# Chunked delta-rule and pooling mixer, then a top-4 expert layer

A Trainium2 kernel in raw Bass, and a series of changes to it. Each change is traced through the code, then its result is given.

The kernel takes 256 tokens of width 1024 through a normalised mixer, whose chunked head work follows the list `ORDER`, and then through 32 gated experts with `TOP_K = 4`. The large input and output projections split each fp32 operand into a rounded part and a remainder, and TensorE accumulates high-by-high, low-by-high and high-by-low products in PSUM. The tensor `rounded` is declared over the same SBUF bytes as the last four units of `ring`, as `hT`, `wring` and `wout`, and as part of `mo`, so a view such as `wout_lo` lies on top of the values it is computed from. Expert weights stream through a ring of 16 slots that the sync queue fills, paced by `unit_used` and `unit_landed`. Each engine has its own instruction list, and explicit semaphores order accesses between engines and between dependent instructions of one engine.

## The inputs

The reference program's inputs, by name, type and shape:

~~~text
x: float32 [1, 256, 1024]
g_mix: float32 [1, 1024]
w_in: float32 [1, 1024, 4624]
conv_w: float32 [1, 4, 1536]
a_log: float32 [1, 8]
dt_bias: float32 [1, 8]
dn_norm: float32 [1, 64]
w_up_a: float32 [1, 512, 1024]
pool_w: float32 [1, 4, 128, 128]
pool_scale: float32 [1, 512]
w_up_b: float32 [1, 512, 1024]
w_out: float32 [1, 1024, 1024]
g_ffn: float32 [1, 1024]
w_router: float32 [1, 1024, 32]
b_router: float32 [1, 32]
w_gate_up: float32 [1, 32, 1024, 2048]
b_gate_up: float32 [1, 32, 2048]
w_down: float32 [1, 32, 1024, 1024]
b_down: float32 [1, 32, 1024]
g_final: float32 [1024]
~~~

## The kernel

This version passes the check below. Parts that the changes do not touch are left out, as marked.

~~~python
from contextlib import ExitStack
import concourse.bass as bass
import numpy as np
from concourse import mybir
F32 = mybir.dt.float32
F32R = mybir.dt.float32r
I32 = mybir.dt.int32
ALU = mybir.AluOpType
ACT = mybir.ActivationFunctionType
AX = mybir.AxisListType
P = 128
D = 1024
L = 256
TT = L // P
KD = D // P
HEADS, HD = 8, 64
HP = HEADS // 2
C = 64
NCH = L // C
SLOTS = HP * NCH
HALF = SLOTS // 2
DN = HEADS * HD
TAPS = 4
POOLS = (2, 4, 8, 16)
UPAD = 16
E = 32
TOP_K = 4
F = D
LIMIT, ALPHA = 7.0, 1.702
EPS = 1e-6
CAP = 64
ROUNDS = L // CAP
UNIT = 2 * D
GU_UNITS = KD
WD_UNITS = F // P // 2
UNITS = GU_UNITS + WD_UNITS
RING = 16
BATCH = 4
GROUP = 4
assert GROUP * UNITS % RING == 0 and E % GROUP == 0
LEVELS = (2, 4, 8, 16, 32)
# ... lines 42 to 48 left out
NCONST = _at
# ... lines 50 to 54 left out
NPARAM = _at
MARK, GONE = -3.2e38, -3.3e38
# ... lines 57 to 62 left out
    def put(name, value):
        a, w = CONSTS[name]
        t[:, a:a + w] = value
# ... lines 66 to 87 left out
GROUPS = ([("k", K0), ("k", K0 + 256), ("q", Q0), ("q", Q0 + 256), ("v", V0), ("v", V0 + 256),
           ("u", U0), ("u", U0 + 256)] + [("gb", GB0 + 256 * i) for i in range(4)]
          + [("z", Z0), ("z", Z0 + 256)] + [("ga", GA0 + 256 * i) for i in range(4)])
W_SLOTS = 4
POOL_GROUPS = 8
WUSE = ([("in", g) for g in range(len(GROUPS))] + [("pool", 0), ("pool", 1)]
        + [("ub", i) for i in range(4)] + [("ua", i) for i in range(4)]
        + [("wo", i) for i in range(4)])
W_ON_DVE = ("ub", "ua", "wo")
def wuse(kind, i):
    n = WUSE.index((kind, i))
    dve = kind in W_ON_DVE
    return n, sum((k in W_ON_DVE) == dve for k, _ in WUSE[:n + 1])
JOBS = ([(n, h) for n in ("KT", "VT", "KK", "KQ", "AT") for h in (0, 1)]
# ... lines 102 to 108 left out
JOB = {j: n for n, j in enumerate(JOBS)}
def schedule():
# ... lines 111 to 113 left out
    def jobs(*names):
        order.extend(("job",) + n for n in names)
    def filler(count=1):
        order.extend(b for b in [next(blocks, None) for _ in range(count)] if b)
    filler()
    order.append(("qsum",))
    filler(2)
    order.append(("qspread",))
    filler(2)
    for name in ("KT", "VT", "KK"):
        jobs((name, 0), (name, 1))
        filler()
    jobs(("KQ", 0), ("KQ", 1), ("AT", 0), ("AT", 1))
    filler(2)
    for b in LEVELS:
        jobs((f"M{b}", 0), (f"M{b}", 1))
        filler()
        if b != LEVELS[-1]:
            jobs((f"TN{b}", 0), (f"TN{b}", 1))
        jobs((f"NT{b}", 0), (f"NT{b}", 1))
# ... lines 134 to 151 left out
ORDER = schedule()
def on_act(job):
    return job[0][0:2] in ("KT", "VT", "AT", "TN", "NT", "WT", "U", "O")
def act_number(job):
    return sum(on_act(j) for j in JOBS[:JOB[job] + 1])
def build_program(nc, x, consts, params, w_in, pool_w, w_up_a, w_up_b, w_out, w_router,
                  w_gate_up, b_gate_up, w_down, b_down, g_final, out):
    with ExitStack() as ctx:
        below = GU_UNITS * UNIT
        with nc.sbuf_tensor("below_rounded", [P, below], F32):
            with nc.sbuf_tensor("rounded", [P, WD_UNITS * UNIT + (2 + 4 + 8 + 2) * D], F32R) as rounded:
                pass
        place, used = {}, [-below]
        def sb(name, shape, dt=F32):
            place[name] = used[0]
            used[0] += -(-int(np.prod(shape[1:])) // 8) * 8
            return ctx.enter_context(nc.sbuf_tensor(name, shape, dt))
        def rounded_at(name, first, size):
            return rounded[:, place[name] + first:place[name] + first + size]
        def sem(name):
            return ctx.enter_context(nc.semaphore(name))
        ps = ctx.enter_context(nc.psum_tensor("ps", [P, 8, 512], F32))
        ring = sb("ring", [P, UNITS, UNIT])
        hT = sb("hT", [P, KD, L])
        wring = sb("wring", [P, 2, KD, 256])
        wout = sb("wout", [P, KD, D])
        mo = sb("mo", [P, 6144])
        cst = sb("cst", [P, NCONST])
        par = sb("par", [P, NPARAM])
        xs = sb("xs", [P, TT, D])
        gates = mo[:, 0:4096].rearrange("p (s k n) -> p s k n", s=2, k=KD)
        zT = mo[:, 4096:5120].rearrange("p (b n) -> p b n", b=HP)
        TTm = mo[:, 5120:6144].rearrange("p (s n) -> p s n", s=SLOTS)
        ub = sb("ub", [P, 2, 4, UPAD + L])
        wrt = sb("wrt", [P, KD, E])
        state = sb("state", [P, 3, HP, C])
        sm = sb("sm", [P, 512])
        flag = sb("flag", [1, 2], I32)
        scr = ring[:, 0:GU_UNITS, :].rearrange("p u n -> p (u n)")
        CP = 4 + L
# ... lines 192 to 196 left out
        def slots(at):
            return scr[:, at:at + SLOTS * C].rearrange("p (s n) -> p s n", s=SLOTS)
        Kb, kd, vtok, F1, F2, A, qkT, egr = (slots(o + i * SLOTS * C) for i in range(8))
        o += 8 * SLOTS * C
        LT = [slots(o), slots(0)]
        AT, N = slots(SLOTS * C), slots(2 * SLOTS * C)
        T, ktok = (wout[:, i].rearrange("p (s n) -> p s n", s=SLOTS) for i in range(2))
        def k_rows(a):
            return a.rearrange("p (k n) -> p k n", k=KD)
        wslot = [wring[:, 0], wring[:, 1]] + [k_rows(ring[:, GU_UNITS + u, :]) for u in (1, 3)]
        w_hi = [k_rows(rounded_at("wout", i * D, 2 * D)) for i in (2, 4)]
        w_lo = [k_rows(rounded_at(name, first, 2 * D)) for name, first in (
            ("wring", 0), ("wring", 2 * D), ("ring", (GU_UNITS + 1) * UNIT),
            ("ring", (GU_UNITS + 3) * UNIT))]
        hT_hi, hT_lo = k_rows(rounded_at("hT", 0, 2 * D)), k_rows(rounded_at("ring", GU_UNITS * UNIT, 2 * D))
        h_full = k_rows(ring[:, GU_UNITS + 2, :])
        wout_hi = k_rows(rounded_at("ring", GU_UNITS * UNIT, KD * D))
        wout_lo = k_rows(rounded_at("wout", 0, KD * D))
        mix_hi, mix_lo = hT_hi, k_rows(rounded_at("mo", 0, 2 * D))
        poolw = wout[:, 6, 0:4 * P].rearrange("p (g n) -> p g n", g=4)
        w_ba = k_rows(wout[:, 6, 4 * P:5 * P])
        WT, U = A, AT
        xn = cq.rearrange("p b n -> p (b n)")[:, 0:TT * D].rearrange("p (t n) -> p t n", t=TT)
        sq = TTm.rearrange("p s n -> p (s n)").rearrange("p (b n) -> p b n", b=HP)
        sg = zT[:, 0:2, :]
# ... lines 222 to 231 left out
        def unit_slot(u):
            s = u % RING
            return ring[:, s, :] if s < UNITS else late_slots[:, s - UNITS, :]
# ... lines 235 to 241 left out
        NPOS = ROUNDS * E + 1
# ... lines 243 to 252 left out
        def cc(name):
            a, w = CONSTS[name]
            return cst[:, a:a + w]
        def pp(name):
            a, w = PARAMS[name]
            return par[:, a:a + w]
# ... lines 259 to 266 left out
        ea = sm[:, 96:104]
        colG, colB, colL, eG, bEG, kdf, egl = (sm[:, 112 + 16 * i:128 + 16 * i] for i in range(7))
        x_landed = [sem(f"x_landed{t}") for t in range(TT)]
        tables_landed = sem("tables_landed")
        small_landed = sem("small_landed")
        w_landed = [sem(f"w_landed{s}") for s in range(W_SLOTS)]
        upa_landed, upb_landed = sem("upa_landed"), sem("upb_landed")
        wout_landed = [sem(f"wout_landed{h}") for h in range(2)]
        late_landed = sem("late_landed")
        out_landed = sem("out_landed")
        pads_zeroed = sem("pads_zeroed")
        ss_ready, var_sqrt, rstd_ready = sem("ss_ready"), sem("var_sqrt"), sem("rstd_ready")
        h_hi_ready, h_split = sem("h_hi_ready"), sem("h_split")
        w_hi_ready, w_lo_pool, w_lo_dve = sem("w_hi_ready"), sem("w_lo_pool"), sem("w_lo_dve")
        wout_hi_ready, wout_lo_pool, wout_lo_dve = sem("wout_hi_ready"), sem("wout_lo_pool"), sem("wout_lo_dve")
        wout_used = sem("wout_used")
        mix_hi_ready, mix_lo_ready = sem("mix_hi_ready"), sem("mix_lo_ready")
        xn_ready, xT_done, hT_ready = sem("xn_ready"), sem("xT_done"), sem("hT_ready")
        w_done, w_act, w_dve = sem("w_done"), sem("w_act"), sem("w_dve")
        conv_ready, sig_ready, silu_ready = sem("conv_ready"), sem("sig_ready"), sem("silu_ready")
        sq_ready, sumsq_done, norm_sqrt, normed = (sem("sq_ready"), sem("sumsq_done"),
                                                   sem("norm_sqrt"), sem("normed"))
# ... lines 289 to 293 left out
        dn_pe, dn_dve, dn_act = sem("dn_pe"), sem("dn_dve"), sem("dn_act")
        tok_scaled, lt_ready = sem("tok_scaled"), sem("lt_ready")
        base_ready, base_t_ready = sem("base_ready"), sem("base_t_ready")
        qg_ready, s_ready = sem("qg_ready"), sem("s_ready")
        z_ready, pooled_ready, pool_step = sem("z_ready"), sem("pooled_ready"), sem("pool_step")
        inv_ready, norms_spread, o_ready = sem("inv_ready"), sem("norms_spread"), sem("o_ready")
        mix_ready, x1_ready, xn2_ready = sem("mix_ready"), sem("x1_ready"), sem("xn2_ready")
        x2T_done, h2T_ready, logits_done = sem("x2T_done"), sem("h2T_ready"), sem("logits_done")
        soft_in, soft_exp, mask_ready, count_done, route_ready = (
            sem("soft_in"), sem("soft_exp"), sem("mask_ready"), sem("count_done"), sem("route_ready"))
        combT_done, combT_ready, zero_ready = sem("combT_done"), sem("combT_ready"), sem("zero_ready")
        flag_ready = sem("flag_ready")
        dve_step = sem("dve_step")
        act_step = sem("act_step")
        unit_landed = [sem(f"unit_landed{s}") for s in range(RING)]
        bias_landed = sem("bias_landed")
# ... lines 310 to 316 left out
        def bank_q(job):
            r = JOB[job] % 3
            return [ps[0:C, 2 + 2 * r, :], ps[C:P, 3 + 2 * r, :]]
        def after_job(eng, job):
            eng.wait_ge(dn_dve, JOB[job] + 1)
            if on_act(job):
                eng.wait_ge(dn_act, act_number(job))
        def flat_banks(first, n):
            return ps[:, first:first + 2, :].rearrange("p b m -> p (b m)").rearrange(
                "p (s n) -> p s n", n=n)
        def hslots(a, h):
            return a[:, h * HALF:(h + 1) * HALF, :]
        def bc(a, n):
            return a.unsqueeze(2).to_broadcast([a.shape[0], a.shape[1], n])
        def rep(a, m):
            return a.unsqueeze(1).to_broadcast([a.shape[0], m, a.shape[1]])
        def chunk(a, n):
            return a.rearrange("p (hp n) c -> p hp n c", hp=HP)[:, :, n, :]
        def low_part(eng, g, ready):
            for b in range(2):
                eng.wait_ge(w_hi_ready, 2 * g + b + 1)
                c = slice(b * P, (b + 1) * P)
                eng.tensor_tensor(w_lo[g % W_SLOTS][:, :, c], wslot[g % W_SLOTS][:, :, c],
                                  w_hi[g % 2][:, :, c].bitcast(F32), ALU.subtract).then_inc(ready, 1)
        def wout_low(eng, k, ready):
            eng.wait_ge(wout_hi_ready, k + 1)
            eng.tensor_tensor(wout_lo[:, k], wout[:, k], wout_hi[:, k].bitcast(F32), ALU.subtract).then_inc(ready, 1)
        block = ctx.enter_context(nc.Block())
        @block.sync
        def _(sp):
            for t in range(TT):
                sp.dma_start(xs[:, t], x[t * P:(t + 1) * P, :]).then_inc(x_landed[t], 16)
            sp.dma_start(cst[:], consts).then_inc(tables_landed, 16)
            sp.dma_start(par[:], params).then_inc(tables_landed, 16)
            w_rows = w_in.rearrange("(k p) n -> p k n", p=P)
            def load_group(g):
                if g >= W_SLOTS:
                    sp.wait_ge(w_done, wuse("in", g - W_SLOTS)[0] + 1)
                col = GROUPS[g][1]
                sp.dma_start(wslot[g % W_SLOTS], w_rows[:, :, col:col + 256]).then_inc(
                    w_landed[g % W_SLOTS], 16)
# ... lines 358 to 362 left out
            for g in range(2, len(GROUPS)):
                load_group(g)
                if g == len(GROUPS) - 1:
                    sp.wait_ge(w_done, wuse("in", g - 2)[0] + 1)
                    sp.dma_start(upb, w_up_b.rearrange("(k p) n -> p k n", p=P)).then_inc(upb_landed, 16)
            def load_unit(e, u, slot):
                if u < GU_UNITS:
                    ins = sp.dma_start(unit_slot(slot), w_gate_up[bass.ds(e, 1), u * P:(u + 1) * P, :].rearrange(
                        "a p n -> p (a n)"))
                else:
                    k = 2 * (u - GU_UNITS)
                    ins = sp.dma_start(
                        unit_slot(slot).rearrange("p (k n) -> p k n", k=2),
                        w_down[bass.ds(e, 1), k * P:(k + 2) * P, :].rearrange("a (k p) n -> p (a k) n", p=P))
                ins.then_inc(unit_landed[slot % RING], 16)
            def load_bias(e):
                sp.dma_start(b_gu, b_gate_up[bass.ds(e, 1), :]).then_inc(bias_landed, 16)
            sp.wait_ge(w_done, wuse("pool", 1)[0] + 1)
            for a in (0, 4):
                sp.dma_start(wout[:, a:a + 4], w_out.rearrange("(k p) n -> p k n", p=P)[
                    :, a:a + 4, :]).then_inc(wout_landed[a // 4], 16)
            sp.dma_start(upa, w_up_a.rearrange("(k p) n -> p k n", p=P)).then_inc(upa_landed, 16)
            sp.wait_ge(o_ready, HP)
            for u in range(GU_UNITS):
                load_unit(0, u, u)
            sp.wait_ge(w_done, wuse("ua", 3)[0] + 1)
            load_bias(0)
            sp.dma_start(b_dn, b_down).then_inc(late_landed, 16)
            sp.dma_start(gfin, g_final.to_broadcast([P, D])).then_inc(late_landed, 16)
            for u in range(RING - UNITS):
                sp.wait_ge(wout_used, u + 1)
                load_unit(1, u, UNITS + u)
            for u in range(GU_UNITS, UNITS):
                if u < UNITS - 1:
                    sp.wait_ge(wout_used, RING - UNITS + u - GU_UNITS + 1)
                else:
                    sp.wait_ge(w_done, wuse("wo", 3)[0] + 1)
                load_unit(0, u, u)
            def load_expert(g, m, e, first=0):
                for u in range(first, UNITS):
                    n = UNITS * m + u
                    if u == RING - UNITS:
                        sp.wait_ge(bias_used, GROUP * g + m)
                        load_bias(e)
                    sp.wait_ge(unit_used, GROUP * UNITS * g + n - RING + 1)
                    load_unit(e, u, n)
            load_expert(0, 1, 1, RING - UNITS)
# ... lines 410 to 427 left out
        def _(pe):
            def bank_free(kind, i):
                n = wuse(kind, i)[0]
                if n >= 2:
                    k2, i2 = WUSE[n - 2]
                    pe.wait_ge(w_dve if k2 in W_ON_DVE else w_act, wuse(k2, i2)[1])
                return n % 2
            def project(g, b):
                bank = bank_free("in", g)
                o_ = ps[:, bank, b * L:(b + 1) * L]
                hi, lo = w_hi[g % 2][:, :, b * P:(b + 1) * P], w_lo[g % W_SLOTS][:, :, b * P:(b + 1) * P]
                pe.wait_ge(w_hi_ready, 2 * g + b + 1)
                for k in range(KD):
                    pe.matmul(o_, hi[:, k], hT_hi[:, k, :], start=k == 0, stop=False)
                if g < POOL_GROUPS:
                    pe.wait_ge(w_lo_pool, 2 * g + b + 1)
                else:
                    pe.wait_ge(w_lo_dve, 2 * (g - POOL_GROUPS) + b + 1)
                for k in range(KD):
                    pe.matmul(o_, lo[:, k], hT_hi[:, k, :], start=False, stop=False)
                if (g, b) == (0, 0):
                    pe.wait_ge(h_split, 4)
                for k in range(KD):
                    mm = pe.matmul(o_, hi[:, k], hT_lo[:, k, :], start=False, stop=k == KD - 1)
                if b == 1:
                    mm.then_inc(w_done, 1)
# ... lines 454 to 530 left out
                pe.wait_ge(xn_ready, t + 1)
                for k in range(KD):
                    mm = pe.transpose(ps[:, 2 + 2 * t + k // 4, (k % 4) * P:(k % 4 + 1) * P],
                                      xn[:, t, k * P:(k + 1) * P], ident)
                    if k % 4 == 3:
                        mm.then_inc(xT_done, 1)
            pe.wait_ge(h_hi_ready, 4)
            def group(g):
                project(g, 0)
                project(g, 1)
            def sums_of_squares(i):
                pe.wait_ge(sq_ready, i + 1)
                if i:
# ... lines 544 to 599 left out
            for what, *which in ORDER:
# ... lines 601 to 604 left out
                elif what == "pool":
# ... lines 606 to 608 left out
                    for g in (2 * i, 2 * i + 1):
                        mm = pe.matmul(ps[:, bank, (g % 2) * L:(g % 2 + 1) * L], poolw[:, g],
                                       ub[:, 0, g, UPAD:], start=True, stop=True)
                    mm.then_inc(w_done, 1)
                elif what == "ub":
                    if which[0] == 0:
                        pe.wait_ge(upb_landed, 16)
                        pe.wait_ge(w_act, wuse("pool", 1)[1])
                    up_project("ub", which[0], upb, ub[:, 1, :, UPAD:])
                elif what == "qsum":
# ... lines 619 to 623 left out
                elif what == "osum":
                    sums_of_squares(2)
            pe.wait_ge(upa_landed, 16)
            pe.wait_ge(o_ready, HP)
            for i in range(4):
                up_project("ua", i, upa, zT)
            def mix_out(i):
                t, c = i // 2, i % 2
                bank = bank_free("wo", i)
                o_, rows, cols = ps[:, bank, :], slice(t * P, (t + 1) * P), slice(c * 512, (c + 1) * 512)
                def low_weights(start):
                    for k in range(KD):
                        if i == 0:
                            if k < KD // 2:
                                pe.wait_ge(wout_lo_pool, k + 1)
                            else:
                                pe.wait_ge(wout_lo_dve, k - KD // 2 + 1)
                        mm = pe.matmul(o_, mix_hi[:, k, rows], wout_lo[:, k, cols], start=start and k == 0,
                                       stop=False)
                        if i == 3 and k % 2 == 1:
                            mm.then_inc(wout_used, 1)
                if i == 3:
                    low_weights(True)
                    for k in range(KD):
                        pe.matmul(o_, mix_hi[:, k, rows], wout_hi[:, k, cols], start=False, stop=False)
                        mm = pe.matmul(o_, mix_lo[:, k, rows], wout_hi[:, k, cols], start=False, stop=k == KD - 1)
                        if k % 2 == 1 and k < KD - 1:
                            mm.then_inc(wout_used, 1)
                    mm.then_inc(w_done, 1)
                    return
                for k in range(KD):
                    if i == 0:
                        pe.wait_ge(mix_hi_ready, k // 2 + 1)
                        pe.wait_ge(wout_hi_ready, k + 1)
                    pe.matmul(o_, mix_hi[:, k, rows], wout_hi[:, k, cols], start=k == 0, stop=False)
                low_weights(False)
                for k in range(KD):
                    if i == 0:
                        pe.wait_ge(mix_lo_ready, k // 2 + 1)
                    mm = pe.matmul(o_, mix_lo[:, k, rows], wout_hi[:, k, cols], start=False, stop=k == KD - 1)
                mm.then_inc(w_done, 1)
            def turn(t):
                pe.wait_ge(xn2_ready, t + 1)
                for k in range(KD):
                    mm = pe.transpose(ps[:, 2 + 2 * t + k // 4, (k % 4) * P:(k % 4 + 1) * P],
                                      xn2[:, t, k * P:(k + 1) * P], ident)
                    if k % 4 == 3:
                        mm.then_inc(x2T_done, 1)
# ... lines 672 to 696 left out
            def y(t, c):
                return ps[:, 4 + 2 * t + c, :]
# ... lines 699 to 707 left out
            def turn_gathered(i):
                pe.wait_ge(rows_copied, i + 1)
                for j in range(4):
                    mm = pe.transpose(ps[:, 3, j * P:(j + 1) * P], xrows[:, j * P:(j + 1) * P], ident)
                mm.then_inc(turned, 1)
# ... lines 713 to 735 left out
            def wait_units(g, n, k, batch):
                if k % batch == 0:
                    for m in range(n, n + batch):
                        pe.wait_ge(unit_landed[m % RING], 16 * (GROUP * UNITS // RING * g + m // RING + 1))
            def expert(g, m, first=False, more=True):
                i = GROUP * g + m
                if not first:
                    start_gate_up(i)
                pe.wait_ge(xe_ready, i + 1)
                for k in range(GU_UNITS):
                    n = UNITS * m + k
                    wait_units(g, n, k, BATCH if more else 1)
                    for a in range(4):
                        r = slice((a % 2) * CAP, (a % 2 + 1) * CAP)
                        mm = pe.matmul(ps[r, a // 2, :], xe[:, k, :], unit_slot(n)[:, a * 512:(a + 1) * 512],
                                       start=False, stop=k == GU_UNITS - 1)
                    mm.then_inc(unit_used, 1)
                pe.wait_ge(selw_ready, i + 1)
                for t in range(TT):
                    mm = pe.transpose(ps[:, 2, t * P:(t + 1) * P], selw[:, t, :], ident)
                mm.then_inc(ct_done, 1)
                if first:
                    start_y()
                else:
                    pe.wait_ge(out_copied, i)
                    scatter()
                if more:
                    gather(i + 1)
                pe.wait_ge(ct_copied, i + 1)
                pe.wait_ge(act_ready, i + 1)
                for j in range(4):
                    mm = pe.transpose(ps[:, 2, j * P:(j + 1) * P], act_a[:, j * P:(j + 1) * P], ident)
                mm.then_inc(actT_done, 1)
                if more:
                    turn_gathered(i + 1)
                pe.wait_ge(actT_copied, i + 1)
                if more:
                    pe.wait_ge(xe_ready, i + 2)
                for k in range(KD):
                    n = UNITS * m + GU_UNITS + k // 2
                    if k % 2 == 0:
                        wait_units(g, n, k // 2, BATCH if more else 1)
                    half, j = k // 4, k % 4
                    lhs = actT[:, j * P + half * CAP:j * P + (half + 1) * CAP]
                    for c in range(2):
                        w = unit_slot(n)[:, (k % 2) * D + c * 512:(k % 2) * D + (c + 1) * 512]
                        mm = pe.matmul(ps[c * CAP:(c + 1) * CAP, 3, :], lhs, w, start=k == 0, stop=k == KD - 1)
                    if k % 2 == 1:
                        mm.then_inc(unit_used, 1)
# ... lines 785 to 814 left out
        def _(dve):
            steps = [0]
            def step(ins):
                steps[0] += 1
                ins.then_inc(dve_step, 1)
                dve.wait_ge(dve_step, steps[0])
            def add_scaled(o_, a, s, b, o0=ALU.mult, o1=ALU.add):
                return dve.scalar_tensor_tensor(out=o_, in0=a, scalar=s, in1=b, op0=o0, op1=o1)
            dve.memset(eps_c, EPS).then_inc(zero_ready, 1)
            junk = zT.rearrange("p b n -> p (b n)")
            def square_sum(v, o_):
                return dve.tensor_tensor_reduce(out=junk[:, 0:v.shape[1]], in0=v, in1=v, scale=1.0, scalar=0.0,
                                                op0=ALU.mult, op1=ALU.add, accum_out=o_)
            def mean_square(t):
                step(square_sum(xs[:, t], ssx[:, t:t + 1]))
                dve.tensor_scalar(ssx[:, t:t + 1], ssx[:, t:t + 1], 1.0 / D, EPS, ALU.mult, ALU.add).then_inc(
                    ss_ready, 1)
            def scale_rows(n, t, o_, ready):
                dve.wait_ge(var_sqrt, n + 1)
                step(dve.reciprocal(rstd[:, t:t + 1], rstd[:, t:t + 1]))
                dve.tensor_scalar(o_[:, t], xs[:, t], rstd[:, t:t + 1], None, ALU.mult).then_inc(ready, 1)
            for t in range(TT):
                dve.wait_ge(x_landed[t], 16)
# ... lines 838 to 841 left out
            for t in range(TT):
                for h in range(2):
                    dve.wait_ge(xT_done, 2 * t + h + 1)
                    dve.tensor_tensor(
                        h_full[:, 4 * h:4 * h + 4, t * P:(t + 1) * P],
                        ps[:, 2 + 2 * t + h, :].rearrange("p (k n) -> p k n", k=4),
                        bc(pp("gmix")[:, 4 * h:4 * h + 4], P), ALU.mult).then_inc(hT_ready, 1)
            for t in range(TT):
                for h in range(2):
                    dve.wait_ge(h_hi_ready, 2 * t + h + 1)
                    part = (slice(None), slice(4 * h, 4 * h + 4), slice(t * P, (t + 1) * P))
                    dve.tensor_tensor(hT_lo[part], h_full[part], hT_hi[part].bitcast(F32),
                                      ALU.subtract).then_inc(h_split, 1)
            conv = pp("conv").rearrange("p (b j) -> p b j", b=12)
            def convolve(g):
                dve.wait_ge(w_act, g + 1)
# ... lines 858 to 866 left out
            def silu(g):
                dve.wait_ge(sig_ready, g + 1)
                dve.tensor_tensor(cq[:, 2 * g:2 * g + 2], cq[:, 2 * g:2 * g + 2], sg, ALU.mult).then_inc(
                    silu_ready, 1)
            def invert_norms(i):
                dve.wait_ge(norm_sqrt, i + 1)
                dve.reciprocal(inv_rows, inv_rows).then_inc(inv_ready, 1)
            def spread(i, hp):
                return ps[:, (2, 2, 6)[i] + hp // 2, (hp % 2) * L:(hp % 2 + 1) * L]
            def normalise(i):
                dve.wait_ge(norms_spread, i + 1)
                for hp in range(HP):
                    v = (kT, qT)[i][:, hp]
                    add_scaled(v, v, (1.0, HD ** -0.5)[i], spread(i, hp), ALU.mult, ALU.mult).then_inc(normed, 1)
# ... lines 881 to 963 left out
            def gated(kind, i):
                n, count = wuse(kind, i)
                dve.wait_ge(w_done, n + 1)
                side = 1 if kind == "ub" else 0
                if i == 0:
                    dve.wait_ge(w_act, wuse("in", len(GROUPS) - 1)[1])
                v = gates[:, side, 2 * i:2 * i + 2]
                dve.tensor_tensor(v, v, ps[:, n % 2, :].rearrange("p (b n) -> p b n", b=2),
                                  ALU.mult).then_inc(w_dve, 1)
            for what, *which in ORDER:
# ... lines 974 to 979 left out
                elif (what, *which) == ("in", 14, 1):
                    dve.wait_ge(w_act, wuse("in", 13)[1])
                    dve.tensor_tensor(zT[:], zT[:], zsig, ALU.mult).then_inc(z_ready, 1)
                elif what == "qsum":
# ... lines 984 to 992 left out
                elif what == "ospread":
                    dve.wait_ge(norms_spread, 3)
                    dve.wait_ge(z_ready, 1)
                    for hp in range(HP):
                        step(add_scaled(zT[:, hp], zT[:, hp], pp("dn"), spread(2, hp), ALU.mult, ALU.mult))
                        dve.tensor_tensor(zT[:, hp], oT[:, hp], zT[:, hp], ALU.mult).then_inc(o_ready, 1)
            def mix_low(i):
                dve.wait_ge(mix_hi_ready, i + 1)
                c = slice(2 * i, 2 * i + 2)
                dve.tensor_tensor(mix_lo[:, c], gates[:, 0, c], mix_hi[:, c].bitcast(F32),
                                  ALU.subtract).then_inc(mix_lo_ready, 1)
            for i in range(4):
                wout_low(dve, KD // 2 + i, wout_lo_dve)
                gated("ua", i)
                dve.wait_ge(w_dve, wuse("ua", i)[1])
                dve.tensor_tensor(gates[:, 0, 2 * i:2 * i + 2], gates[:, 0, 2 * i:2 * i + 2],
                                  gates[:, 1, 2 * i:2 * i + 2], ALU.add).then_inc(mix_ready, 1)
                if i:
                    mix_low(i - 1)
            mix_low(3)
            def add_mixer(i):
                t, c = i // 2, i % 2
                n, count = wuse("wo", i)
                dve.wait_ge(w_done, n + 1)
                v = xs[:, t, c * 512:(c + 1) * 512]
                dve.tensor_tensor(v, v, ps[:, n % 2, :], ALU.add).then_inc(w_dve, 1)
                dve.wait_ge(w_dve, count)
                step(square_sum(v, half_ss[:, c:c + 1]))
                if c == 1:
                    step(dve.tensor_tensor(ssx[:, t:t + 1], half_ss[:, 0:1], half_ss[:, 1:2], ALU.add))
                    dve.tensor_scalar(ssx[:, t:t + 1], ssx[:, t:t + 1], 1.0 / D, EPS, ALU.mult, ALU.add).then_inc(
                        ss_ready, 1)
            def empty_turned(t):
# ... lines 1026 to 1049 left out
            def build_sel(i):
                for t in range(TT):
                    ins = dve.tensor_scalar(sel[:, t], cc("iota")[:, 0:CAP], pos[:, t, bass.ds(i, 1)], None,
                                            ALU.is_equal)
                ins.then_inc(sel_ready, 1)
            def build_selw(i):
                for t in range(TT):
                    ins = dve.tensor_scalar(selw[:, t], cc("iota"), pos[:, t, bass.ds(i, 1)],
                                            comb[:, t, bass.ds(i, 1)], ALU.is_equal, ALU.mult)
                ins.then_inc(selw_ready, 1)
# ... lines 1060 to 1099 left out
            def expert(i, more=True):
                dve.wait_ge(gathered, i + 1)
                if more:
                    build_sel(i + 1)
                dve.wait_ge(unit_used, UNITS * i + GU_UNITS)
                dve.tensor_scalar(gmin, ps[:, 0, :], LIMIT, None, ALU.min).then_inc(gmin_ready, 1)
                dve.tensor_scalar(act_t, ps[:, 1, :], LIMIT, -LIMIT, ALU.min, ALU.max).then_inc(gu_read, 1)
                dve.wait_ge(gu_read, i + 1)
                add_scaled(act_t, act_t, 1.0, gmin, ALU.add, ALU.mult).then_inc(up_ready, 1)
                dve.wait_ge(up_ready, i + 1)
                dve.wait_ge(gate_sig, i + 1)
                dve.tensor_tensor(act_a, act_t, sig, ALU.mult).then_inc(act_ready, 1)
                if more:
                    dve.wait_ge(ct_done, i + 1)
                    build_selw(i + 1)
                    empty_gather(i + 1)
            def first_expert(i):
                build_sel(i)
                build_selw(i)
                empty_gather(i)
# ... lines 1120 to 1135 left out
            for t in range(TT):
                dve.wait_ge(f_sqrt, t + 1)
                step(dve.reciprocal(rstd[:, t:t + 1], rstd[:, t:t + 1]))
                add_scaled(xn2[:, t], xs[:, t], rstd[:, t:t + 1], gfin, ALU.mult, ALU.mult).then_inc(fin_ready, 1)
        @block.scalar
        def _(act):
            fn = act.activation
            def copy(o_, i_):
                return act.copy(o_, i_)
            act.wait_ge(zero_ready, 1)
            def root(n, t):
                act.wait_ge(ss_ready, n + 1)
                fn(rstd[:, t:t + 1], ssx[:, t:t + 1], ACT.Sqrt).then_inc(var_sqrt, 1)
            root(0, 0)
            root(1, 1)
            def high_part(g):
                if g >= 2:
                    act.wait_ge(w_done, wuse("in", g - 2)[0] + 1)
                act.wait_ge(w_landed[g % W_SLOTS], 16 * (g // W_SLOTS + 1))
                for b in range(2):
                    c = slice(b * P, (b + 1) * P)
                    copy(w_hi[g % 2][:, :, c], wslot[g % W_SLOTS][:, :, c]).then_inc(w_hi_ready, 1)
            high_part(0)
            for t in range(TT):
                for h in range(2):
                    act.wait_ge(hT_ready, 2 * t + h + 1)
                    part = (slice(None), slice(4 * h, 4 * h + 4), slice(t * P, (t + 1) * P))
                    copy(hT_hi[part], h_full[part]).then_inc(h_hi_ready, 1)
            high_part(1)
            def to_conv(g):
                act.wait_ge(w_done, g + 1)
                copy(cpad[:, 2 * g:2 * g + 2, 4:], ps[:, g % 2, :].rearrange("p (b n) -> p b n", b=2)).then_inc(
                    w_act, 1)
            def sigmoid(g):
                act.wait_ge(conv_ready, 2 * g + 2)
                act.wait_ge(silu_ready, g)
                fn(sg, cq[:, 2 * g:2 * g + 2], ACT.Sigmoid).then_inc(sig_ready, 1)
            def square(i):
                act.wait_ge(silu_ready, 2 * i + 2)
                if i:
                    act.wait_ge(sumsq_done, i)
                fn(sq, (kT, qT)[i], ACT.Square).then_inc(sq_ready, 1)
            def norm_root(i, scale=1.0):
                act.wait_ge(sumsq_done, i + 1)
                if i:
                    act.wait_ge(norms_spread, i)
                fn(inv_rows, ps[0:HEADS, 7, 0:L], ACT.Sqrt, bias=eps_c[0:HEADS], scale=scale).then_inc(norm_sqrt, 1)
            to_conv(0)
            high_part(2)
            act.wait_ge(ba_read, 1)
            act.wait_ge(tables_landed, 32)
            fn(ab, ab, ACT.Exp, scale=-1.0).then_inc(act_step, 1)
            fn(ea, pp("alog"), ACT.Exp)
            act.wait_ge(act_step, 1)
# ... lines 1190 to 1221 left out
            for what, *which in ORDER:
# ... lines 1223 to 1254 left out
                elif what == "pool":
                    i = which[0]
                    n = wuse("pool", i)[0]
                    act.wait_ge(w_done, n + 1)
                    if i == 0:
                        act.wait_ge(pooled_ready, 4)
# ... lines 1261 to 1265 left out
                elif what == "osquare":
                    act.wait_ge(dn_dve, len(JOBS))
                    act.wait_ge(dn_act, act_number(("O", NCH - 1)))
                    fn(sq, oT, ACT.Square).then_inc(sq_ready, 1)
                elif what == "qsum":
                    norm_root(1)
                elif what == "osum":
                    norm_root(2, 1.0 / HD)
            act.wait_ge(w_done, wuse("ub", 3)[0] + 1)
            for k in range(KD):
                act.wait_ge(wout_landed[k // 4], 16)
                copy(wout_hi[:, k], wout[:, k]).then_inc(wout_hi_ready, 1)
            for i in range(4):
                act.wait_ge(mix_ready, i + 1)
                copy(mix_hi[:, 2 * i:2 * i + 2], gates[:, 0, 2 * i:2 * i + 2]).then_inc(mix_hi_ready, 1)
            root(2, 0)
            root(3, 1)
            soft = rt[:, 224:288].rearrange("p (t e) -> p t e", t=TT)
            act.wait_ge(soft_in, TT)
            fn(soft, soft, ACT.Exp).then_inc(soft_exp, 1)
            def copy_rows(i):
                act.wait_ge(gathered, i + 1)
                copy(xrows, ps[:, 3, :]).then_inc(rows_copied, 1)
            copy_rows(0)
            act.wait_ge(combT_done, 1)
            copy(combT, ps[0:E, 6, 128:128 + L]).then_inc(combT_ready, 1)
            def expert(i, more=True):
                act.wait_ge(gmin_ready, i + 1)
                fn(sig, gmin, ACT.Sigmoid, scale=ALPHA).then_inc(gate_sig, 1)
                act.wait_ge(ct_done, i + 1)
                act.wait_ge(scattered, TT * (i + 1))
                copy(ctS, ps[:, 2, 0:L]).then_inc(ct_copied, 1)
                if more:
                    copy_rows(i + 1)
                act.wait_ge(actT_done, i + 1)
                copy(actT, ps[:, 2, :]).then_inc(actT_copied, 1)
                act.wait_ge(unit_used, UNITS * (i + 1))
                copy(outS, ps[:, 3, :]).then_inc(out_copied, 1)
            with act.Fori(0, E - 1) as i:
                expert(i)
# ... lines 1306 to 1309 left out
                copy_rows(E)
                with act.Fori(E, ROUNDS * E - 1) as i:
                    expert(i)
                expert(ROUNDS * E - 1, more=False)
                act.nop()
            squares = mo[:, 0:D]
            for t in range(TT):
                act.wait_ge(y_ready, t + 1)
                fn(squares, xs[:, t], ACT.Square, accum_out=ssx[:, t:t + 1]).then_inc(ssf_ready, 1)
                act.wait_ge(ssf_ready, t + 1)
                fn(rstd[:, t:t + 1], ssx[:, t:t + 1], ACT.Sqrt, bias=eps_c, scale=1.0 / D).then_inc(f_sqrt, 1)
        @block.gpsimd
        def _(pool):
            steps = [0]
            def step(ins):
                steps[0] += 1
                ins.then_inc(pool_step, 1)
                pool.wait_ge(pool_step, steps[0])
            tt = pool.tensor_tensor
            pool.memset(cpad[:, :, 0:4], 0.0).then_inc(pads_zeroed, 1)
            for g in range(POOL_GROUPS - 1):
                low_part(pool, g, w_lo_pool)
            pool.wait_ge(tables_landed, 32)
            pool.wait_ge(f_exp, 1)
            tt(F2, F2, rep(cc("upper"), SLOTS), ALU.mult).then_inc(f_ready, 1)
            pool.wait_ge(f_exp, 2)
            step(tt(F1, F1, rep(cc("lower"), SLOTS), ALU.mult))
            tt(F1, F1, bc(colB, C), ALU.mult).then_inc(f_ready, 1)
# ... lines 1338 to 1340 left out
            def scale_tokens(h):
                for o_, src, jobname, f in ((Kb, ktok, "KT", bEG), (vtok, vtok, "VT", colB), (kd, ktok, "KT", kdf)):
                    after_job(pool, (jobname, h))
                    tt(hslots(o_, h), hslots(src, h), bc(f[:, h * HALF:(h + 1) * HALF], C), ALU.mult).then_inc(
                        tok_scaled, 1)
            for n, b in enumerate(LEVELS):
# ... lines 1347 to 1352 left out
                if n == 0:
                    for h in range(2):
                        step(tt(hslots(TTm, h), hslots(AT, h), rep(cc("m1t"), HALF), ALU.mult))
                        tt(hslots(TTm, h), rep(eye, HALF), hslots(TTm, h), ALU.subtract).then_inc(base_t_ready, 1)
                if n in (1, 2):
                    scale_tokens(n - 1)
                if n != len(LEVELS) - 1:
                    continue
                pool.wait_ge(w_act, wuse("in", 7)[1])
                after_job(pool, ("KQ", 1))
                u, s2, W = ub[:, 0], ub[:, 1], UPAD + L
# ... lines 1364 to 1367 left out
                inv = cc("inv").rearrange("p (g n) -> p g n", g=4)
                for g in range(4):
                    s_ = (s2[:, 0], usum[:, 0], s2[:, 2], usum[:, 2])[g]
                    step(tt(s_[:, UPAD:2 * UPAD], s_[:, UPAD:2 * UPAD], inv[:, g], ALU.mult))
                    step(pool.tensor_scalar(s_[:, 2 * UPAD:], s_[:, 2 * UPAD:], 1.0 / POOLS[g], None, ALU.mult))
                    tt(u[:, g, UPAD:], s_[:, UPAD:], u[:, g, UPAD:], ALU.subtract).then_inc(pooled_ready, 1)
            for k in range(KD // 2):
                wout_low(pool, k, wout_lo_pool)
INPUTS = ("x", "consts", "params", "w_in", "pool_w", "w_up_a", "w_up_b", "w_out", "w_router",
          "w_gate_up", "b_gate_up", "w_down", "b_down", "g_final")
def kernel(**inputs):
    import concourse.bacc as bacc
    from concourse.bass_utils import run_bass_kernel_spmd
    a = {k: np.asarray(v) for k, v in inputs.items()}
    def rows(v):
        return np.broadcast_to(v.reshape(1, -1), (P, v.size))
    conv = a["conv_w"][0].T.reshape(3, HP, P, TAPS)[[1, 0, 2]].reshape(12, P, TAPS)
# ... lines 1385 to 1400 left out
    for name in INPUTS:
        v = np.ascontiguousarray(arrays[name])
        launch[f"in_{name}"] = v
        args.append(nc.dram_tensor(f"in_{name}", v.shape, mybir.dt.from_np(v.dtype), kind="ExternalInput").ap())
    out = nc.dram_tensor("out", (L, D), F32, kind="ExternalOutput").ap()
# ... lines 1406 to 1409 left out
~~~

## The check

Each version is built for the chip and then run in the instruction-level simulator with its race detector on. The run must end, and the outputs must be finite and agree with the reference within bounds. A version can fail by a data race (a PSUM bank conflict among them), a semaphore race, a deadlock, NaN or inf, wrong values, a read of memory that it has not written, or a refusal by the build. The simulator fills memory that was never written with NaN and refuses most reads of bytes that still belong to an earlier tile.

## Change 1, to the kernel above

~~~diff
--- before.py
+++ after.py
@@ -276,7 +276,7 @@
         out_landed = sem("out_landed")
         pads_zeroed = sem("pads_zeroed")
         ss_ready, var_sqrt, rstd_ready = sem("ss_ready"), sem("var_sqrt"), sem("rstd_ready")
-        h_hi_ready, h_split = sem("h_hi_ready"), sem("h_split")
+        h_hi_act, h_hi_dve, h_split = sem("h_hi_act"), sem("h_hi_dve"), sem("h_split")
         w_hi_ready, w_lo_pool, w_lo_dve = sem("w_hi_ready"), sem("w_lo_pool"), sem("w_lo_dve")
         wout_hi_ready, wout_lo_pool, wout_lo_dve = sem("wout_hi_ready"), sem("wout_lo_pool"), sem("wout_lo_dve")
         wout_used = sem("wout_used")
@@ -534,7 +534,8 @@
                                       xn[:, t, k * P:(k + 1) * P], ident)
                     if k % 4 == 3:
                         mm.then_inc(xT_done, 1)
-            pe.wait_ge(h_hi_ready, 4)
+            pe.wait_ge(h_hi_act, 2)
+            pe.wait_ge(h_hi_dve, 2)
             def group(g):
                 project(g, 0)
                 project(g, 1)
@@ -846,9 +847,13 @@
                         h_full[:, 4 * h:4 * h + 4, t * P:(t + 1) * P],
                         ps[:, 2 + 2 * t + h, :].rearrange("p (k n) -> p k n", k=4),
                         bc(pp("gmix")[:, 4 * h:4 * h + 4], P), ALU.mult).then_inc(hT_ready, 1)
+            for h in range(2):
+                dve.wait_ge(hT_ready, 2 + h + 1)
+                part = (slice(None), slice(4 * h, 4 * h + 4), slice(P, 2 * P))
+                dve.tensor_copy(hT_hi[part], h_full[part]).then_inc(h_hi_dve, 1)
             for t in range(TT):
                 for h in range(2):
-                    dve.wait_ge(h_hi_ready, 2 * t + h + 1)
+                    dve.wait_ge((h_hi_act, h_hi_dve)[t], h + 1)
                     part = (slice(None), slice(4 * h, 4 * h + 4), slice(t * P, (t + 1) * P))
                     dve.tensor_tensor(hT_lo[part], h_full[part], hT_hi[part].bitcast(F32),
                                       ALU.subtract).then_inc(h_split, 1)
@@ -1148,19 +1153,19 @@
                 fn(rstd[:, t:t + 1], ssx[:, t:t + 1], ACT.Sqrt).then_inc(var_sqrt, 1)
             root(0, 0)
             root(1, 1)
-            def high_part(g):
+            def high_part(g, blocks=(0, 1)):
                 if g >= 2:
                     act.wait_ge(w_done, wuse("in", g - 2)[0] + 1)
                 act.wait_ge(w_landed[g % W_SLOTS], 16 * (g // W_SLOTS + 1))
-                for b in range(2):
+                for b in blocks:
                     c = slice(b * P, (b + 1) * P)
                     copy(w_hi[g % 2][:, :, c], wslot[g % W_SLOTS][:, :, c]).then_inc(w_hi_ready, 1)
-            high_part(0)
-            for t in range(TT):
-                for h in range(2):
-                    act.wait_ge(hT_ready, 2 * t + h + 1)
-                    part = (slice(None), slice(4 * h, 4 * h + 4), slice(t * P, (t + 1) * P))
-                    copy(hT_hi[part], h_full[part]).then_inc(h_hi_ready, 1)
+            high_part(0, (0,))
+            for h in range(2):
+                act.wait_ge(hT_ready, h + 1)
+                part = (slice(None), slice(4 * h, 4 * h + 4), slice(0, P))
+                copy(hT_hi[part], h_full[part]).then_inc(h_hi_act, 1)
+            high_part(0, (1,))
             high_part(1)
             def to_conv(g):
                 act.wait_ge(w_done, g + 1)
@@ -1313,6 +1318,7 @@
                 expert(ROUNDS * E - 1, more=False)
                 act.nop()
             squares = mo[:, 0:D]
+            fn(rstd, ssx, ACT.Sqrt)
             for t in range(TT):
                 act.wait_ge(y_ready, t + 1)
                 fn(squares, xs[:, t], ACT.Square, accum_out=ssx[:, t:t + 1]).then_inc(ssf_ready, 1)
~~~

The change divides the rounding of `h_full` into `hT_hi` between ScalarE and VectorE with separate semaphores, moves the second block of `high_part(0)` later, and adds a square root from `ssx` into `rstd` before the final loop. Two things are to be checked: whether `h_hi_act` and `h_hi_dve` cover every read of `hT_hi`, and whether the added `fn(rstd, ssx, ACT.Sqrt)` is ordered against all other accesses of `ssx` and `rstd`.

ScalarE rounds tokens 0 to 127 into `hT_hi` and raises `h_hi_act` to 2. VectorE's two `tensor_copy` calls write tokens 128 to 255 after `hT_ready` 3 and 4 and raise `h_hi_dve` to 2. TensorE waits for 2 on both before `project`, and each VectorE subtraction waits on `(h_hi_act, h_hi_dve)[t]` at `h + 1`, the count of the part it reads. These reads are covered, and `w_hi_ready` still counts block 0 before block 1.

The added `fn(rstd, ssx, ACT.Sqrt)` reads both columns of `ssx` and increments no semaphore. The next ScalarE instruction, the `Square` for t = 0, waits only for `y_ready` and writes `ssx[:, 0:1]` through `accum_out`. Since the root signals nothing, `y_ready` cannot carry its completion. The Trainium skill's ScalarE page has back-to-back ACTIVATEs overlapping, so the write is unordered against the read: a data race.

The read takes two columns and the write comes from a 1024-element sum, so on a chip the read may well end first; the detector's rule is what breaks.

Verdict: it fails with a data race.

Result: the version failed with a data race.

~~~text
RaceCondition: Single-core race (core 0)
WRITE(sm) without proper synchronization with prior op READ(sm) which is Activation instruction #295, but this WRITE is only synchronized with Activation instructions through #294.
Prior Instruction I-6422 : ACT Activation out=[dt.float32@sm_set+2:[[512, 128], [1, 2]]] in=[dt.float32@sm_set:[[512, 128], [1, 2]], 0, 1, 0] func=ActivationFunctionType.Sqrt 
Current Instruction I-6425 : ACT Activation wait:S[y_ready]>=1 out=[dt.float32@mo_set:[[6144, 128], [1, 1024]], dt.float32@sm_set:[[512, 128], [1, 1]]] in=[dt.float32@xs_set:[[2048, 128], [1, 1024]], 0, 1, 0] func=ActivationFunctionType.Square  update:S[ssf_ready]++1
~~~

## Change 2, to the kernel above

~~~diff
--- before.py
+++ after.py
@@ -279,7 +279,6 @@
         h_hi_ready, h_split = sem("h_hi_ready"), sem("h_split")
         w_hi_ready, w_lo_pool, w_lo_dve = sem("w_hi_ready"), sem("w_lo_pool"), sem("w_lo_dve")
         wout_hi_ready, wout_lo_pool, wout_lo_dve = sem("wout_hi_ready"), sem("wout_lo_pool"), sem("wout_lo_dve")
-        wout_used = sem("wout_used")
         mix_hi_ready, mix_lo_ready = sem("mix_hi_ready"), sem("mix_lo_ready")
         xn_ready, xT_done, hT_ready = sem("xn_ready"), sem("xT_done"), sem("hT_ready")
         w_done, w_act, w_dve = sem("w_done"), sem("w_act"), sem("w_dve")
@@ -389,15 +388,11 @@
             load_bias(0)
             sp.dma_start(b_dn, b_down).then_inc(late_landed, 16)
             sp.dma_start(gfin, g_final.to_broadcast([P, D])).then_inc(late_landed, 16)
+            sp.wait_ge(w_done, wuse("wo", 3)[0] + 1)
+            for u in range(GU_UNITS, UNITS):
+                load_unit(0, u, u)
             for u in range(RING - UNITS):
-                sp.wait_ge(wout_used, u + 1)
                 load_unit(1, u, UNITS + u)
-            for u in range(GU_UNITS, UNITS):
-                if u < UNITS - 1:
-                    sp.wait_ge(wout_used, RING - UNITS + u - GU_UNITS + 1)
-                else:
-                    sp.wait_ge(w_done, wuse("wo", 3)[0] + 1)
-                load_unit(0, u, u)
             def load_expert(g, m, e, first=0):
                 for u in range(first, UNITS):
                     n = UNITS * m + u
@@ -631,32 +626,18 @@
                 t, c = i // 2, i % 2
                 bank = bank_free("wo", i)
                 o_, rows, cols = ps[:, bank, :], slice(t * P, (t + 1) * P), slice(c * 512, (c + 1) * 512)
-                def low_weights(start):
-                    for k in range(KD):
-                        if i == 0:
-                            if k < KD // 2:
-                                pe.wait_ge(wout_lo_pool, k + 1)
-                            else:
-                                pe.wait_ge(wout_lo_dve, k - KD // 2 + 1)
-                        mm = pe.matmul(o_, mix_hi[:, k, rows], wout_lo[:, k, cols], start=start and k == 0,
-                                       stop=False)
-                        if i == 3 and k % 2 == 1:
-                            mm.then_inc(wout_used, 1)
-                if i == 3:
-                    low_weights(True)
-                    for k in range(KD):
-                        pe.matmul(o_, mix_hi[:, k, rows], wout_hi[:, k, cols], start=False, stop=False)
-                        mm = pe.matmul(o_, mix_lo[:, k, rows], wout_hi[:, k, cols], start=False, stop=k == KD - 1)
-                        if k % 2 == 1 and k < KD - 1:
-                            mm.then_inc(wout_used, 1)
-                    mm.then_inc(w_done, 1)
-                    return
                 for k in range(KD):
                     if i == 0:
                         pe.wait_ge(mix_hi_ready, k // 2 + 1)
                         pe.wait_ge(wout_hi_ready, k + 1)
                     pe.matmul(o_, mix_hi[:, k, rows], wout_hi[:, k, cols], start=k == 0, stop=False)
-                low_weights(False)
+                for k in range(KD):
+                    if i == 0:
+                        if k < KD // 2:
+                            pe.wait_ge(wout_lo_pool, k + 1)
+                        else:
+                            pe.wait_ge(wout_lo_dve, k - KD // 2 + 1)
+                    pe.matmul(o_, mix_hi[:, k, rows], wout_lo[:, k, cols], start=False, stop=False)
                 for k in range(KD):
                     if i == 0:
                         pe.wait_ge(mix_lo_ready, k // 2 + 1)
~~~

The change gives all four `mix_out` calls one matmul order, removes `wout_used`, and makes the sync queue wait once on `w_done` before loading expert 0's remaining units and then expert 1's first ones. Two things are to be checked: whether that `w_done` wait covers every access to the memory these loads overwrite, and whether each `mix_out` accumulation reads its `wout_hi`, `wout_lo` and `mix_lo` parts only once written.

`WUSE` has 32 entries, so `wuse("wo", 3)[0] + 1` is 32, raised by the last matmul of `mix_out(3)`. Expert 0's units 8 to 11 overwrite `wout_hi`, 8192 floats from `ring` slot 8. Expert 1's go to slots 12 to 15, which the kernel released at `wout_used` 1 to 4, on earlier matmuls of `mix_out(3)`. The Trainium skill's TensorE page states that matmuls complete in program order, so 32 lies behind all those reads. Each slot has its own `unit_landed`, so swapping the two loops changes no count, and `mix_out` needs none of these loads.

Call 0 waits up to 8 on `wout_hi_ready` and up to 4 on each of `mix_hi_ready`, `wout_lo_pool`, `wout_lo_dve` and `mix_lo_ready`. ScalarE makes 8 and 4 copies, GpSimd 4 subtractions, VectorE 4 of each kind. Calls 1 to 3 follow on the same queue, so every part is already written. Each call is one group of 24 matmuls, with `start` on the first and `stop` on the last, in a bank that `bank_free` has waited for.

Verdict: it passes the check.

Result: the version passed the check.

## Change 3, on top of change 2

~~~diff
--- before.py
+++ after.py
@@ -279,6 +279,7 @@
         h_hi_ready, h_split = sem("h_hi_ready"), sem("h_split")
         w_hi_ready, w_lo_pool, w_lo_dve = sem("w_hi_ready"), sem("w_lo_pool"), sem("w_lo_dve")
         wout_hi_ready, wout_lo_pool, wout_lo_dve = sem("wout_hi_ready"), sem("wout_lo_pool"), sem("wout_lo_dve")
+        wout_used = sem("wout_used")
         mix_hi_ready, mix_lo_ready = sem("mix_hi_ready"), sem("mix_lo_ready")
         xn_ready, xT_done, hT_ready = sem("xn_ready"), sem("xT_done"), sem("hT_ready")
         w_done, w_act, w_dve = sem("w_done"), sem("w_act"), sem("w_dve")
@@ -388,11 +389,15 @@
             load_bias(0)
             sp.dma_start(b_dn, b_down).then_inc(late_landed, 16)
             sp.dma_start(gfin, g_final.to_broadcast([P, D])).then_inc(late_landed, 16)
-            sp.wait_ge(w_done, wuse("wo", 3)[0] + 1)
+            for u in range(RING - UNITS):
+                sp.wait_ge(wout_used, u + 1)
+                load_unit(1, u, UNITS + u)
             for u in range(GU_UNITS, UNITS):
+                if u < UNITS - 1:
+                    sp.wait_ge(wout_used, RING - UNITS + u - GU_UNITS + 1)
+                else:
+                    sp.wait_ge(w_done, wuse("wo", 3)[0] + 1)
                 load_unit(0, u, u)
-            for u in range(RING - UNITS):
-                load_unit(1, u, UNITS + u)
             def load_expert(g, m, e, first=0):
                 for u in range(first, UNITS):
                     n = UNITS * m + u
@@ -625,23 +630,10 @@
             def mix_out(i):
                 t, c = i // 2, i % 2
                 bank = bank_free("wo", i)
-                o_, rows, cols = ps[:, bank, :], slice(t * P, (t + 1) * P), slice(c * 512, (c + 1) * 512)
                 for k in range(KD):
-                    if i == 0:
-                        pe.wait_ge(mix_hi_ready, k // 2 + 1)
-                        pe.wait_ge(wout_hi_ready, k + 1)
-                    pe.matmul(o_, mix_hi[:, k, rows], wout_hi[:, k, cols], start=k == 0, stop=False)
-                for k in range(KD):
-                    if i == 0:
-                        if k < KD // 2:
-                            pe.wait_ge(wout_lo_pool, k + 1)
-                        else:
-                            pe.wait_ge(wout_lo_dve, k - KD // 2 + 1)
-                    pe.matmul(o_, mix_hi[:, k, rows], wout_lo[:, k, cols], start=False, stop=False)
-                for k in range(KD):
-                    if i == 0:
-                        pe.wait_ge(mix_lo_ready, k // 2 + 1)
-                    mm = pe.matmul(o_, mix_lo[:, k, rows], wout_hi[:, k, cols], start=False, stop=k == KD - 1)
+                    pe.wait_ge(mix_ready, k // 2 + 1)
+                    mm = pe.matmul(ps[:, bank, :], gates[:, 0, k, t * P:(t + 1) * P],
+                                   wout[:, k, c * 512:(c + 1) * 512], start=k == 0, stop=k == KD - 1)
                 mm.then_inc(w_done, 1)
             def turn(t):
                 pe.wait_ge(xn2_ready, t + 1)
@@ -977,20 +969,11 @@
                     for hp in range(HP):
                         step(add_scaled(zT[:, hp], zT[:, hp], pp("dn"), spread(2, hp), ALU.mult, ALU.mult))
                         dve.tensor_tensor(zT[:, hp], oT[:, hp], zT[:, hp], ALU.mult).then_inc(o_ready, 1)
-            def mix_low(i):
-                dve.wait_ge(mix_hi_ready, i + 1)
-                c = slice(2 * i, 2 * i + 2)
-                dve.tensor_tensor(mix_lo[:, c], gates[:, 0, c], mix_hi[:, c].bitcast(F32),
-                                  ALU.subtract).then_inc(mix_lo_ready, 1)
             for i in range(4):
-                wout_low(dve, KD // 2 + i, wout_lo_dve)
                 gated("ua", i)
                 dve.wait_ge(w_dve, wuse("ua", i)[1])
                 dve.tensor_tensor(gates[:, 0, 2 * i:2 * i + 2], gates[:, 0, 2 * i:2 * i + 2],
                                   gates[:, 1, 2 * i:2 * i + 2], ALU.add).then_inc(mix_ready, 1)
-                if i:
-                    mix_low(i - 1)
-            mix_low(3)
             def add_mixer(i):
                 t, c = i // 2, i % 2
                 n, count = wuse("wo", i)
~~~

The change makes `mix_out` one pass of matmuls on `gates` and `wout`, removes `mix_low` and VectorE's `wout_low` calls, and restores the sync queue's waits on `wout_used`. Two things are to be checked: whether `wout_used` is incremented to each count the sync queue waits for, and whether `wout` holds the landed weights whenever `mix_out` reads it, given GpSimd's `wout_low` writes to `wout_lo`.

The sync queue waits for `wout_used` 1 to 4 before the `UNITS + u` loads and 5 to 7 before units 8 to 10. The version it starts from does not define `wout_used`, and the new `mix_out` increments only `w_done`. The count stays 0, the queue parks at its first wait, and expert 0's units 8 to 11 never load. That is a deadlock, but it cannot show before TensorE parks in `wait_units`, after `mix_out`, which needs none of those loads.

`wout_lo = k_rows(rounded_at("wout", 0, KD * D))` lies on the bytes of `wout`. GpSimd still runs `wout_low(pool, k, wout_lo_pool)` for k = 0 to 3, so each `wout[:, k]` is replaced by its rounding remainder. The first matmul of `mix_out(0)` reads `wout[:, 0]` after `mix_ready` 1, which VectorE raises on adding two `gates` blocks. The waits on `wout_lo_pool` went with the deleted pass, so GpSimd's write and this read are unordered. It is a data race, met first, and the matmul can take weights or remainders.

Verdict: it fails with a data race.

Result: the version failed with a data race.

~~~text
RaceCondition: Single-core race (core 0)
READ(wout) without proper synchronization with prior op WRITE(rounded) which is Pool instruction #63, but this READ is only synchronized with Pool instructions through #62.
Prior Instruction I-6469 :  PL TensorTensor wait:S[wout_hi_ready]>=1 out=[dt.float32r@rounded_set+14336:[[24576, 128], [1, 1024]]] in=[dt.float32@wout_set:[[8192, 128], [1, 1024]], dt.float32@rounded_set:[[24576, 128], [1, 1024]]] op=AluOpType.subtract  update:S[wout_lo_pool]++1
Current Instruction I-3246 :  PE Matmult wait:S[mix_ready]>=1 out=[dt.float32@ps_set:[[4096, 128], [1, 512]]] in=[dt.float32@wout_set:[[8192, 128], [1, 512]], dt.float32@mo_set:[[6144, 128], [1, 128]]] start_tensor_calc=True stop_tensor_calc=False tile_size=(128, 128) tile_position=(0, 0) 
  Fi
~~~
